# A change to a kernel

A Trainium2 kernel in Tile for eight cores. Each change is traced through the code before it is run; then its result is given, and at the end why.

## The inputs

From the reference program:

~~~python
D_MODEL = 1024
BATCH = 1
SEQ = 512
DEPTH = 2
GRID_W = 64
CTX_LEN = 256
N_MIXERS = 4
NORM_EPS = 1e-6
ROPE_THETA = 10000.0
HEAD_DIM = 64
BLOCK = 128
NEG_INF = -1e30
DIFF_HEADS = D_MODEL // (2 * HEAD_DIM)
DIFF_V_DIM = 2 * HEAD_DIM
DIFF_QK_WIDTH = 2 * DIFF_HEADS * HEAD_DIM
DIFF_V_WIDTH = DIFF_HEADS * DIFF_V_DIM
SHORT_CONV_W = 3
WIN_Q_HEADS = D_MODEL // HEAD_DIM
WIN_KV_HEADS = 4
WIN_GROUP = WIN_Q_HEADS // WIN_KV_HEADS
WINDOW = 128
SPAN = BLOCK + 2 * WINDOW
CONF_CONV_W = 31
D_FF = -(-(8 * D_MODEL) // (3 * 256)) * 256
kernel_name = "hybrid_interleaved_diffusion_block"
_drawn_inputs = setup_float32
def setup_float32(seed: int = 0) -> dict:
    key = jax.random.key(0)
    keys = iter(jax.random.split(key, 48))
    def nrm(shape, std):
        return jax.random.normal(next(keys), shape, jnp.float32) * std
    def gain(shape):
        return 1.0 + nrm(shape, 0.05)
    d = D_MODEL
    n_a, n_b, n_c, n_d = (_n_layers_of(k) for k in range(N_MIXERS))
    return {
        "x": nrm((BATCH, SEQ, d), 1.0),
        "c": nrm((BATCH, d), 1.0),
        "ctx": nrm((BATCH, CTX_LEN, d), 1.0),
        "c_ctx": nrm((d,), 1.0),
        "ada_w": nrm((DEPTH, d, 6 * d), 0.5 * d ** -0.5),
        "ada_b": nrm((DEPTH, 6 * d), 0.02),
        "norm1": gain((DEPTH, d)),
        "norm2": gain((DEPTH, d)),
        "ffn_w_gate_up": nrm((DEPTH, d, 2 * D_FF), d ** -0.5),
        "ffn_w_down": nrm((DEPTH, D_FF, d), D_FF ** -0.5),
        "diff_w_qkv": nrm((n_a, d, 2 * DIFF_QK_WIDTH + DIFF_V_WIDTH), d ** -0.5),
        "diff_w_o": nrm((n_a, DIFF_V_WIDTH, d), DIFF_V_WIDTH ** -0.5),
        "diff_q_norm": gain((n_a, HEAD_DIM)),
        "diff_k_norm": gain((n_a, HEAD_DIM)),
        "diff_lam_q1": nrm((n_a, HEAD_DIM), 0.1),
        "diff_lam_k1": nrm((n_a, HEAD_DIM), 0.1),
        "diff_lam_q2": nrm((n_a, HEAD_DIM), 0.1),
        "diff_lam_k2": nrm((n_a, HEAD_DIM), 0.1),
        "diff_subln": gain((n_a, DIFF_V_DIM)),
        "sc_w_in": nrm((n_b, d, 3 * d), d ** -0.5),
        "sc_conv_w": nrm((n_b, SHORT_CONV_W, d), SHORT_CONV_W ** -0.5),
        "sc_w_out": nrm((n_b, d, d), d ** -0.5),
        "win_w_qkv": nrm((n_c, d, (WIN_Q_HEADS + 2 * WIN_KV_HEADS) * HEAD_DIM), d ** -0.5),
        "win_w_o": nrm((n_c, d, d), d ** -0.5),
        "win_q_norm": gain((n_c, HEAD_DIM)),
        "win_k_norm": gain((n_c, HEAD_DIM)),
        "win_sink": nrm((n_c, WIN_Q_HEADS), 0.5),
        "cf_w_pw1": nrm((n_d, d, 2 * d), d ** -0.5),
        "cf_b_pw1": nrm((n_d, 2 * d), 0.01),
        "cf_dw_w": nrm((n_d, CONF_CONV_W, d), CONF_CONV_W ** -0.5),
        "cf_dw_b": nrm((n_d, d), 0.01),
        "cf_ln_g": gain((n_d, d)),
        "cf_ln_b": nrm((n_d, d), 0.01),
        "cf_w_pw2": nrm((n_d, d, d), d ** -0.5),
        "cf_b_pw2": nrm((n_d, d), 0.01),
    }
def setup_float32(seed=0):
    import zlib
    import numpy as np
    out = dict(_drawn_inputs(seed))
    spreads = {}
    factors = {'diff_q_norm': 8.0,
     'diff_k_norm': 8.0,
     'diff_lam_q1': 200.0,
     'diff_lam_k1': 3.383,
     'diff_lam_q2': 3.51,
     'diff_subln': 4.124,
     'norm2': 3.703}
    for name, (base, spread) in spreads.items():
        noise = np.random.default_rng([zlib.crc32(name.encode()), seed]).standard_normal(out[name].shape)
        drawn = base * np.exp(spread * noise) if base else spread * noise
        out[name] = jnp.asarray(drawn.astype(out[name].dtype))
    for name, factor in factors.items():
        out[name] = (out[name] * factor).astype(out[name].dtype)
    return out
def setup_inputs():
    return {k: jnp.asarray(v).astype(jnp.bfloat16) for k, v in setup_float32(0).items()}
~~~

## The kernel

This version passes the check below. Parts that the changes do not touch are left out, as marked.

~~~python
from contextlib import ExitStack
import math
import numpy as np
import ml_dtypes
import concourse.bass as bass
from concourse import mybir
BF = mybir.dt.bfloat16
F32 = mybir.dt.float32
HF = mybir.dt.float16
ACT = mybir.ActivationFunctionType
ALU = mybir.AluOpType
AX = mybir.AxisListType
ENG = mybir.EngineType
NOSYNC = mybir.DependencyInfo(mybir.DependencyClass.NoSync, mybir.DependencyReason.DATA)
SYNC = mybir.DependencyInfo(mybir.DependencyClass.Sync, mybir.DependencyReason.DATA)
P = 128
NC = 8
GROUPS = [list(range(NC))]
EPS = 1e-6
LAM_INIT = 0.2
TAB_LE = "natural_log_exp_and_others"
TAB_SILU = "silu_and_others"
def input_shard_spec():
    return {"ffn_w_down": (None, ("core_a", "core_b", "hbm"), None)}
# ... lines 25 to 41 left out
def kernel(tc, ins, outs):
    with tc.manual_schedule(engines={ENG.PE, ENG.Activation, ENG.DVE}):
        _body(tc, ins, outs)
def _body(tc, ins, outs):
# ... lines 46 to 56 left out
    def T(shape, dt, name):
        return pools[0].tile(shape, dt, name=name, tag=name)
    def K(shape, dt, name):
        return sb.tile(shape, dt, name=name)
    def after(inst, prev, kind=NOSYNC):
        tc.add_manual_dep(inst.ins, prev.ins.name, kind, reason="order")
    gates = {}
    def gate(name, inst):
        for l in gates.get(name, ()):
            after(l, inst, SYNC)
    queue = []
    def ld(dst, src, win=None, lim=3):
        l = nc.sync.dma_start(out=dst, in_=src)
        if queue:
            after(l, queue[-1])
        if len(queue) >= lim:
            after(l, queue[-lim], SYNC)
        queue.append(l)
        if win:
            gates.setdefault(win, []).append(l)
        return l
    def kp(src):
        return src.rearrange("(k p) c -> p k c", p=P)
    xa = T([P, 6, 1024], BF, "xa")
    own = T([96, 1024], BF, "own")
    cm = K([P, 4, P], BF, "cm")
    ada0 = T([P, 8, 256], BF, "ada0")
    cr = T([16, P], BF, "cr")
    va = T([112, P], BF, "va")
    vb = T([21, P], BF, "vb")
    ct = T([P, 2, 64], F32, "ct")
    wqkv = T([P, 8, 384], BF, "wqkv")
    W = ins["diff_w_qkv"][0]
# ... lines 90 to 98 left out
    nc.scalar.dma_start(out=ct[:], in_=ct_d[:])
    ld(own[0:64], ins["x"][0, bass.ds(pid * 64, 64), :], lim=99)
    ld(own[64:96], ins["ctx"][0, bass.ds(pid * 32, 32), :], lim=99)
    ld(ada0[:], kp(ins["ada_w"][0][:, bass.ds(pid * 256, 256)]), lim=99)
    nc.gpsimd.dma_start(out=va[0:16], in_=ins["norm1"].rearrange("l (k p) -> (l k) p", p=P))
    nc.gpsimd.dma_start(out=va[16:112], in_=ins["ada_b"].rearrange("l (k p) -> (l k) p", p=P))
    nc.gpsimd.dma_start(out=vb[0:16], in_=ins["norm2"].rearrange("l (k p) -> (l k) p", p=P))
    nc.gpsimd.dma_start(out=vb[16:17], in_=ins["diff_subln"][:])
    nc.gpsimd.dma_start(out=vb[17:18].rearrange("o (a c) -> o a c", a=2), in_=ins["diff_q_norm"][0:1, :].unsqueeze(1).broadcast_to([1, 2, 64]))
    nc.gpsimd.dma_start(out=vb[18:19].rearrange("o (a c) -> o a c", a=2), in_=ins["diff_k_norm"][0:1, :].unsqueeze(1).broadcast_to([1, 2, 64]))
    for j, n in enumerate(("diff_lam_q1", "diff_lam_q2", "diff_lam_k1", "diff_lam_k2")):
        nc.gpsimd.dma_start(out=vb[19 + j // 2:20 + j // 2, 64 * (j % 2):64 * (j % 2) + 64], in_=ins[n][0:1, :])
    for i in (2, 3):
        ld(xa[:, i:i + 1, :], xsrc[:, i:i + 1, :], lim=99)
    for i in range(2):
        ld(xa[:, 4 + i:5 + i, :], csrc[:, i:i + 1, :])
    def qk_cols(j):
        for m in range(2):
            c0 = (1 - j) * 128 + 64 * m
            ld(wqkv[:, :, c0:c0 + 64], kp(W[:, bass.ds(pid * 64 + (j * 1024 + m * 512), 64)]), lim=4)
# ... lines 119 to 130 left out
    def load_gu(l, win=None):
        g = wgu[l]
        for j in range(4):
            for q in range(2):
                ld(g[:, 2 * j:2 * j + 2, q * 352:(q + 1) * 352],
                   kp(ins["ffn_w_gate_up"][l][256 * j:256 * j + 256, bass.ds(pid * 352 + q * 2816, 352)]), win)
    def load_d(l, win=None):
        for j in range(3):
            w = 96 if j == 2 else 128
            ld(wd[l][0:w, j, :], ins["ffn_w_down"][l][j * P:j * P + w, :], win)
# ... lines 141 to 157 left out
    load_d(1, "B")
    ident, perm, bones, ones = (cm[:, j, :] for j in range(4))
    epst = K([P, 2], F32, "epst")
    nc.vector.memset(epst[:, 0:1], EPS)
    nc.vector.memset(epst[:, 1:2], -math.log(8.0))
    zz = K([P, 512], BF, "zz")
    nc.vector.memset(zz[:], 0.0)
    wp = [None]
    def warm(n, w=512, pw=None):
        if pw is None:
            pw = wp[0].tile([P, 512], F32, name="pw", tag="bk")
        for _ in range(n):
            nc.tensor.matmul(pw[:, 0:w], lhsT=zz[:, 0:P], rhs=zz[:, 0:w], start=True, stop=True)
    def gather(dst, src, pat="R p f -> S p R f"):
        with tc.collective(replica_groups=GROUPS, shared_outs=[dst], sems=1) as cc:
            (s,) = cc.sems
            inc = cc.remote_dma_broadcast_einops(dst, src, remote_sem=s, repeat=pat)
            cc.wait_inc(s, inc, acquire=[dst])
            return cc.last_trigger
    with tc.psum_pool(name="pa", bufs=4) as pa:
        wp[0] = pa
        def bank(name, dt=F32, shape=None, pool=None):
            return (pool or pa).tile(shape or [P, 512], dt, name=name, tag="bk")
        warm(3)
        cs = T([P, 2, 8, 64], F32, "cs")
        exps = []
        for p0 in (0, 32, 64, 96):
            sl = slice(p0, p0 + 32)
            if p0 % 64 == 0:
                src = ct[sl, :, 0:8].unsqueeze(3).broadcast_to([32, 2, 8, 64])
            else:
                src = ct[sl].unsqueeze(2).broadcast_to([32, 2, 8, 64])
            exps.append((cs[sl], src))
        cos, sin = (cs[:, j].rearrange("p r c -> p (r c)") for j in range(2))
        xT = T([P, 8, 512], BF, "xT")
        xcT = T([P, 8, 256], HF, "xcT")
        mA_s = T([P, 4], F32, "mA_s")
        rw_s = T([3, 96], HF, "rw_s")
        rwg = T([3, 8, 96], HF, "rwg")
        mA = T([P, 8, 4], F32, "mA")
        ew = T([3, P], BF, "ew")
        sel = T([3, 1], BF, "sel")
        e2 = T([96, 3], HF, "e2")
        br = [T([3, P], HF, f"br{j}") for j in range(3)]
        nc.vector.memset(ew[:], 64.0 * EPS)
        nc.vector.memset(ew[0:2], 0.0)
        nc.vector.memset(sel[:], 0.0)
        nc.vector.memset(sel[0:2], 1.0)
        nc.vector.memset(e2[:], 0.0)
        for t in br:
            nc.vector.memset(t[:], 0.0)
        pvc = bank("pvc", BF, [P, 1024])
        nc.tensor.transpose(pvc[:, 0:16], cr[:], ident[0:16, 0:16])
        e16 = T([P, 16], F32, "e16")
        nc.scalar.activation(e16[:], pvc[:, 0:16], ACT.Exp, scale=-1.0)
        nc.vector.tensor_scalar(out=e16[:], in0=e16[:], scalar1=1.0, scalar2=None, op0=ALU.add)
        nc.vector.reciprocal(e16[:], e16[:])
        cT = T([P, 2, 8], HF, "cT")
        nc.vector.tensor_tensor(out=cT[:].rearrange("p a k -> p (a k)"), in0=pvc[:, 0:16], in1=e16[:], op=ALU.mult)
        def flip(i, eng):
            px = bank("px", BF, [P, 8, P])
            for k in range(8):
                nc.tensor.transpose(px[:, k, :], xa[:, i, k * P:(k + 1) * P], ident)
            eng(xT[:, :, i * P:(i + 1) * P], px[:])
        flip(0, nc.vector.tensor_copy)
        flip(1, nc.vector.tensor_copy)
        warm(2)
        ss = T([96, 2], F32, "ss")
        junk = T([96, 1024], BF, "junk")
        nc.scalar.activation(junk[:], own[:], ACT.Square, accum_out=ss[:, 0:1])
        nc.scalar.activation(ss[:, 0:1], ss[:, 0:1], ACT.Ln, bias=epst[0:96, 0:1], scale=1.0 / 1024)
        nc.scalar.activation(e2[0:64, 0:1], ss[0:64, 0:1], ACT.Exp, scale=0.5)
        nc.scalar.activation(e2[64:96, 1:2], ss[64:96, 0:1], ACT.Exp, scale=0.5)
        nc.scalar.activation(e2[:, 2:3], ss[:, 0:1], ACT.Exp, scale=1.0)
        ss = T([96, 2], F32, "ss")
        junk = T([96, 1024], BF, "junk")
        nc.scalar.activation(junk[:], own[:], ACT.Square, accum_out=ss[:, 0:1])
        nc.scalar.activation(ss[:, 0:1], ss[:, 0:1], ACT.Ln, bias=epst[0:96, 0:1], scale=1.0 / 1024)
        nc.scalar.activation(e2[0:64, 0:1], ss[0:64, 0:1], ACT.Exp, scale=0.5)
        nc.scalar.activation(e2[64:96, 1:2], ss[64:96, 0:1], ACT.Exp, scale=0.5)
        nc.scalar.activation(e2[:, 2:3], ss[:, 0:1], ACT.Exp, scale=1.0)
        flip(1, nc.vector.tensor_copy)
        warm(1)
        pv = bank("pv", BF, [P, 1024])
        nc.tensor.transpose(pv[:, 0:112], va[:], ident[0:112, 0:112])
        vaT = K([P, 112], F32, "vaT")
        nc.vector.tensor_copy(vaT[:], pv[:, 0:112])
        n1T, abT = vaT[:, 0:16], vaT[:, 16:112]
        pv2 = bank("pv2", BF, [P, 1024])
        nc.tensor.transpose(pv2[:, 0:21], vb[:], ident[0:21, 0:21])
        vbT = K([P, 21], F32, "vbT")
        nc.vector.tensor_copy(vbT[:], pv2[:, 0:21])
        vcT = K([P, 3], F32, "vcT")
        n2T = vbT[:, 0:16]
        subT, qnT, knT, cwT = vbT[:, 16:17], vbT[:, 17:18], vbT[:, 18:19], vcT[:]
        prow = bank("prow")
        nc.tensor.matmul(prow[0:3, 0:96], lhsT=e2[:], rhs=ident[0:96, 0:96], start=True, stop=True)
        nc.scalar.copy(rw_s[:], prow[0:3, 0:96])
        pm = bank("pm")
        for j in range(2):
            for k in range(8):
                nc.tensor.matmul(pm[:, 2 * j:2 * j + 2], lhsT=ada0[:, k, j * 128:(j + 1) * 128], rhs=cT[:, :, k],
                                 start=(k == 0), stop=(k == 7))
        nc.vector.tensor_copy(mA_s[:], pm[:, 0:4])
        warm(1)
        with tc.collective(replica_groups=GROUPS, shared_outs=[mA[:], rwg[:]], sems=2) as cc:
            for j, (dst, src) in enumerate(((mA, mA_s), (rwg, rw_s))):
                inc = cc.remote_dma_broadcast_einops(dst[:], src[:], remote_sem=cc.sems[j], repeat="R p f -> S p R f")
                cc.wait_inc(cc.sems[j], inc, acquire=[dst[:]])
        for dst, src in exps:
            nc.gpsimd.tensor_copy(dst, src)
        flip(2, nc.scalar.copy)
        flip(3, nc.vector.tensor_copy)
        warm(3)
        mAv = mA[:, :, 0:4].rearrange("p r (j c) -> p r j c", c=2)
        sh1 = T([P, 4, 2, 2], HF, "sh1")
        S1 = T([P, 4, 2, 2], F32, "S1")
        def ab(src):
            return src.rearrange("p (r j) -> p r j", j=2).unsqueeze(3).broadcast_to([P, 4, 2, 2])
        nc.vector.tensor_tensor(out=S1[:], in0=mAv[:, 4:8], in1=ab(abT[:, 8:16]), op=ALU.add)
        nc.vector.scalar_tensor_tensor(out=S1[:], in0=S1[:], scalar=1.0, in1=ab(n1T[:, 0:8]), op0=ALU.add, op1=ALU.mult)
        nc.vector.tensor_tensor(out=sh1[:], in0=mAv[:, 0:4], in1=ab(abT[:, 0:8]), op=ALU.add)
        for h in range(2):
            px = bank("px", BF, [P, 4, 256])
            for k in range(4):
                for i in range(2):
                    nc.tensor.transpose(px[:, k, i * P:(i + 1) * P], xa[:, 4 + i, (4 * h + k) * P:(4 * h + k + 1) * P], ident)
            for k in range(4 * h, 4 * h + 4):
                S = S1[:, k // 2, k % 2, 1:2]
                if h:
                    nc.scalar.activation(xcT[:, k, :], px[:, k % 4, :], ACT.Copy, scale=S)
                else:
                    nc.vector.tensor_scalar(out=xcT[:, k, :], in0=px[:, k % 4, :], scalar1=S, scalar2=None, op0=ALU.mult)
        warm(2)
        Wl = T([P, 8, 384], HF, "Wl")
        def fold(eng, dst, lo, k, c):
            S = S1[:, k // 2, k % 2, c:c + 1]
            if eng is nc.scalar:
                nc.scalar.activation(dst, wqkv[:, k, lo:lo + 128], ACT.Copy, scale=S)
            else:
                eng.tensor_scalar(out=dst, in0=wqkv[:, k, lo:lo + 128], scalar1=S, scalar2=None, op0=ALU.mult)
        kT = T([P, 768], HF, "kT")
        qTs = [T([P, 256], HF, "qTa"), T([P, 256], HF, "qTb")]
        def kstep(pq, w, c0, k, src, n=512, lo=0):
            nc.tensor.matmul(pq[:, 0:n], lhsT=w[:, k, c0:c0 + 128], rhs=src[:, k, lo:lo + n], start=(k == 0), stop=False)
        def rows(lo, hi):
            return rwg[:, lo // 64:hi // 64, 0:64] if lo < 512 else rwg[:, :, 64:96]
        def v3(ap, lo):
            return ap.rearrange("p (r t) -> p r t", t=64 if lo < 512 else 32)
        def shift(pq, j, lo, hi):
            nc.tensor.matmul(v3(pq[:, 0:hi - lo], lo), lhsT=br[j][:], rhs=rows(lo, hi), start=False, stop=True)
        bcs = [T([P, 2], HF, f"bcs{j}") for j in range(3)]
        pbs = {}
        def brow(j):
            pbs[j] = p_ = bank("pbr")
            for k in range(8):
                nc.tensor.matmul(p_[:, 0:2], lhsT=wqkv[:, k, j * 128:(j + 1) * 128], rhs=sh1[:, k // 2, k % 2, :], start=(k == 0), stop=(k == 7))
            nc.scalar.copy(bcs[j][:], p_[:, 0:2])
        def brow2(j):
            nc.tensor.matmul(pbs[j][0:2, 128:256], lhsT=bcs[j][:], rhs=ident, start=True, stop=True)
            nc.scalar.copy(br[j][0:2, :], pbs[j][0:2, 128:256])
        brow(0)
        for k in range(8):
            fold(nc.vector, Wl[:, k, 0:128], 0, k, 0)
        for k in (4, 5):
            fold(nc.scalar, Wl[:, k, 128:256], 128, k, 0)
        pqk = pg.tile([P, 1024], F32, name="pqk", tag="S")
        for k in range(8):
            kstep(pqk, Wl, 0, k, xT)
            if k == 5:
                brow2(0)
        shift(pqk, 0, 0, 512)
        sqk = T([P, 512], BF, "sqk")
        nc.scalar.activation(sqk[:], pqk[:, 0:512], ACT.Square)
        pqc = pg.tile([P, 1024], F32, name="pqc", tag="S")
        brow(1)
        for k in range(8):
            kstep(pqc, wqkv, 0, k, xcT, 256)
            if k == 5:
                brow2(1)
        shift(pqc, 0, 512, 768)
        lam = K([P, 8], F32, "lam")
        lq = T([P, 2], F32, "lq")
        onef = T([P, P], F32, "onef")
        nc.gpsimd.memset(onef[:], 1.0)
        nc.gpsimd.memset(lq[:], 0.0)
        for j in range(2):
            sl = slice(64 * j, 64 * j + 64)
            nc.gpsimd.tensor_tensor(out=lq[sl, j:j + 1], in0=vbT[sl, 19:20], in1=vbT[sl, 20:21], op=ALU.mult)
        nlam, Li, nlL, epsL = lam[:, 2:3], lam[:, 4:5], lam[:, 5:6], lam[:, 6:7]
        g08 = K([P, 1], F32, "g08")
        def lam_ops():
            nc.vector.scalar_tensor_tensor(out=nlam, in0=lam[:, 1:2], scalar=-LAM_INIT, in1=lam[:, 0:1], op0=ALU.add, op1=ALU.subtract)
            nc.vector.scalar_tensor_tensor(out=lam[:, 3:4], in0=nlam, scalar=-1.0, in1=nlam, op0=ALU.mult, op1=ALU.max)
            nc.vector.tensor_scalar(out=lam[:, 3:4], in0=lam[:, 3:4], scalar1=1.0, scalar2=None, op0=ALU.max)
            nc.vector.reciprocal(Li, lam[:, 3:4])
            nc.vector.tensor_tensor(out=nlL, in0=nlam, in1=Li, op=ALU.mult)
            nc.vector.scalar_tensor_tensor(out=epsL, in0=Li, scalar=EPS, in1=Li, op0=ALU.mult, op1=ALU.mult)
            nc.vector.tensor_scalar(out=g08[:], in0=subT, scalar1=1.0 - LAM_INIT, scalar2=None, op0=ALU.mult)
        def head_sq(pq, lo, n, nm):
            sq = T([P, n], BF, "sq" + nm)
            nc.scalar.activation(sq[:], pq[:, lo:lo + n], ACT.Square)
            return sq
        def head_uv(pq, lo, n, gain, nm, tlo=0):
            u = T([P, n], HF, "u" + nm)
            v = T([P, n], HF, "v" + nm)
            for t, tab in ((u, cos), (v, sin)):
                nc.vector.scalar_tensor_tensor(out=t[:], in0=pq[:, lo:lo + n], scalar=gain, in1=tab[:, tlo:tlo + n], op0=ALU.mult, op1=ALU.mult)
            return u, v
        def head_sum(lo, n, nm, sq):
            pss = bank("pss" + nm)
            nc.tensor.matmul(v3(pss[:, 0:n], lo), lhsT=ew[:], rhs=rows(lo, lo + n), start=True, stop=False)
            nc.tensor.matmul(pss[:, 0:n], lhsT=bones, rhs=sq[:], start=False, stop=True)
            return pss
        def head_r(n, nm, pss, bias):
            r = T([P, n], F32, "r" + nm)
            nc.scalar.activation(r[:], pss[:, 0:n], ACT.Ln, scale=1.0 / 64)
            nc.scalar.activation(r[:], r[:], ACT.Exp, scale=-0.5, bias=bias)
            return r
        def head_rope(n, nm, uv):
            pr = bank("pr" + nm)
            nc.tensor.matmul(pr[:, 0:n], lhsT=ident, rhs=uv[0][:], start=True, stop=False)
            nc.tensor.matmul(pr[:, 0:n], lhsT=perm, rhs=uv[1][:], start=False, stop=True)
            return pr
        rt = T([P, 6], F32, "rt")
        rwt = T([3, 768], HF, "rwt")
        nc.gpsimd.tensor_copy(v3(rwt[:, 0:512], 0), rows(0, 512))
        nc.gpsimd.tensor_copy(v3(rwt[:, 512:768], 512), rows(512, 768))
        for k in range(4):
            fold(nc.vector, Wl[:, k, 128:256], 128, k, 0)
        for k in (6, 7):
            fold(nc.gpsimd, Wl[:, k, 128:256], 128, k, 0)
        for k in range(8):
            fold(nc.gpsimd, Wl[:, k, 256:384], 256, k, 0)
        sqc = head_sq(pqc, 0, 256, "c")
        pssk = head_sum(0, 512, "k", sqk)
        pqa = bank("pqa")
        for k in range(8):
            kstep(pqa, Wl, 128, k, xT, 256, 0)
        shift(pqa, 1, 0, 256)
        uvk = head_uv(pqk, 0, 512, knT, "k")
        rk = head_r(512, "k", pssk, 0.0)
        sq0 = head_sq(pqa, 0, 256, "qa")
        uv0 = head_uv(pqa, 0, 256, qnT, "qa")
        pssc = head_sum(512, 256, "c", sqc)
        prk = head_rope(512, "k", uvk)
        pss0 = head_sum(0, 256, "qa", sq0)
        pr0 = head_rope(256, "qa", uv0)
        rc = head_r(256, "c", pssc, 0.0)
        r0_ = head_r(256, "qa", pss0, epst[:, 1:2])
        nc.vector.tensor_tensor(out=kT[:, 0:512], in0=prk[:], in1=rk[:], op=ALU.mult)
        nc.vector.scalar_tensor_tensor(out=kT[:, 512:768], in0=pqc[:, 0:256], scalar=knT, in1=rc[:], op0=ALU.mult, op1=ALU.mult)
        nc.vector.tensor_tensor(out=qTs[0][:], in0=pr0[:, 0:256], in1=r0_[:], op=ALU.mult)
        cTk = K([P, 8], HF, "cTk")
        nc.gpsimd.tensor_copy(cTk[:], cT[:, 0, :])
        mB_s = T([P, 4], F32, "mB_s")
        mB = K([P, 8, 4], F32, "mB")
        spools = [pg, pg]
        scount = [0]
        def stile(nm, dt=F32):
            p_ = spools[scount[0] % 3]
            scount[0] += 1
            return p_.tile([P, 1024 if dt is F32 else 2048], dt, name=nm, tag="S")
        st = {}
        def s_mm(i, m):
            if m == 0:
                st[i] = dict(sm=T([P, 8], F32, f"sm{i}"), dd=T([P, 2, P], BF, f"dd{i}"), e=[], S=[])
            S = stile("S")
            st[i]["S"].append(S)
            for lo, hi in ((0, 512), (512, 768)):
                nc.tensor.matmul(S[:, lo:hi], lhsT=qTs[i // 2][64 * m:64 * m + 64, (i % 2) * P:(i % 2 + 1) * P], rhs=kT[64 * m:64 * m + 64, lo:hi],
                                 start=True, stop=True)
        def s_max(i, m):
            nc.vector.tensor_reduce(out=st[i]["sm"][:, m:m + 1], in_=st[i]["S"][m][:, 0:768], axis=AX.X, op=ALU.max, negate=True)
        def s_exp(i, m):
            sm = st[i]["sm"]
            e = T([P, 768], BF, f"e{i % 2}_{m}")
            nc.scalar.activation(e[:], st[i]["S"][m][:, 0:768], ACT.Exp, bias=sm[:, m:m + 1], scale=1.0, accum_out=sm[:, 2 + m:3 + m])
            st[i]["e"].append(e)
        s_mm(0, 0)
        s_max(0, 0)
        s_exp(0, 0)
        s_mm(0, 1)
        s_max(0, 1)
        s_exp(0, 1)
        pmm = bank("pmm")
        for j in range(4):
            for k in range(8):
                nc.tensor.matmul(pmm[:, 64 * j:64 * j + 64], lhsT=ada1a[:, k, j * 128:(j + 1) * 128],
                                 rhs=cT[:, 0, k:k + 1].broadcast_to([P, 64]), start=(k == 0), stop=(k == 7))
        brow(2)
        pl = bank("pl")
        for i in range(6):
            nc.tensor.matmul(pl[:, 256 + i:257 + i], lhsT=rwt[:, i * P:(i + 1) * P], rhs=sel[:], start=True, stop=True)
        nc.tensor.matmul(pl[:, 264:266], lhsT=onef[:], rhs=lq[:], start=True, stop=True)
        brow2(2)
        nc.scalar.copy(mB_s[:], pmm[:, 0:256].rearrange("p (j o) -> p j o", o=64)[:, :, 0])
        gather(mB[:], mB_s[:])
        nc.scalar.activation(lam[:, 0:2], pl[:, 264:266], ACT.Exp)
        plt = T([P, 6], F32, "plt")
        nc.scalar.copy(plt[:], pl[:, 256:262])
    oTn = K([P, 512], BF, "oTn")
    oall = K([P, 8, 64], BF, "oall")
    mB1 = K([P, 8, 6], F32, "mB1")
    nag0 = [K([P, 8, 2, 64], BF, f"nag0{q}") for q in range(4)]
    nag0r = K([P, 8, 64], F32, "nag0r")
    mod0 = K([P, 4, 8], F32, "mod0")
    S2a = K([P, 8], F32, "S2a")
    sh2a = K([P, 8], HF, "sh2a")
    h0 = K([P, 8, 64], F32, "h0")
    dw = K([P, 3, P], BF, "dw")
    b0 = K([P, 8], F32, "b0")
    mB1_s = K([P, 6], F32, "mB1_s")
    COLS = [(0, 128), (128, 256), (256, 352)]
    GU = [(352 * h + c0, 352 * h + c1) for h in range(2) for c0, c1 in COLS]
    def col_mm(pb_, w, tiles, sh):
        for j, (c0, c1) in enumerate(tiles):
            for k in range(8):
                nc.tensor.matmul(pb_[0:c1 - c0, 64 * j:64 * j + 64], lhsT=w[:, k, c0:c1], rhs=sh[:, k:k + 1].broadcast_to([P, 64]),
                                 start=(k == 0), stop=(k == 7))
    def col_take(pb_, n, b):
        cols = pb_[:, 0:384].rearrange("p (j o) -> p j o", o=64)[:, :, 0]
        if n == 6:
            for lo in (0, 3):
                nc.vector.tensor_copy(b[:, lo:lo + 2], cols[:, lo:lo + 2])
                nc.vector.tensor_copy(b[0:96, lo + 2:lo + 3], cols[0:96, lo + 2:lo + 3])
        else:
            nc.vector.tensor_copy(b[:, 0:n], cols[:, 0:n])
    ro = T([P, 512], F32, "ro")
    osq = T([P, 512], BF, "osq")
    with tc.psum_pool(name="pb", bufs=1, reuse_waits="tile") as pb, tc.psum_pool(name="pb1", bufs=1, reuse_waits="tile") as pb1:
        def scores(i, m):
            s_mm(i, m)
            s_max(i, m)
            s_exp(i, m)
        def weights(i):
            sm = st[i]["sm"]
            nc.vector.reciprocal(sm[:, 4:6], sm[:, 2:4])
            for mm in range(2):
                (nc.gpsimd if mm and i < 3 else nc.vector).tensor_scalar(out=st[i]["dd"][:, mm, :], in0=ident, scalar1=sm[:, 4 + mm:5 + mm],
                                        scalar2=(Li if mm == 0 else nlL), op0=ALU.mult, op1=ALU.mult)
        def combine(i):
            pt = pb1.tile([P, 512], F32, name="pt", tag="pt")
            for kt in range(6):
                d = pt[:, kt * P:(kt + 1) * P] if kt < 4 else py[:, (kt - 4) * P:(kt - 3) * P]
                for m in range(2):
                    nc.tensor.matmul(d, lhsT=st[i]["e"][m][:, kt * P:(kt + 1) * P], rhs=st[i]["dd"][:, m, :],
                                     start=(m == 0), stop=(m == 1))
            st[i]["pt"] = pt
            st[i]["at"] = T([P, 6, P], BF, f"at{i % 2}")
        def evac_a(i):
            nc.scalar.copy(st[i]["at"][:, 0:4, :].rearrange("p k q -> p (k q)"), st[i]["pt"][:])
        def evac_v(i):
            nc.vector.tensor_copy(st[i]["at"][:, 4:6, :].rearrange("p k q -> p (k q)"), py[:, 0:256])
        def values(i):
            for kt in range(6):
                nc.tensor.matmul(py[:, 256 + (i % 2) * P:384 + (i % 2) * P], lhsT=vv[:, kt, :], rhs=st[i]["at"][:, kt, :],
                                 start=(kt == 0), stop=(kt == 5))
        def keep():
            nc.vector.tensor_copy(o01[:], py[:, 256:512])
        def opart(lo):
            return (o01[:] if lo == 0 else py[:, 256:512]), st["pos"][:, 2 * lo:2 * lo + 256]
        def onorm1(lo, hi):
            if lo == 0:
                st["pos"] = stile("pos")
            po, pos = opart(lo)
            nc.scalar.activation(osq[:, lo:hi], po, ACT.Square)
            nc.tensor.matmul(pos, lhsT=ones, rhs=osq[:, lo:hi], start=True, stop=True)
        def onorm2(lo, hi):
            po, pos = opart(lo)
            nc.scalar.activation(ro[:, lo:hi], pos, ACT.Ln, bias=epsL, scale=1.0 / 128)
            nc.scalar.activation(ro[:, lo:hi], ro[:, lo:hi], ACT.Exp, scale=-0.5)
            nc.vector.scalar_tensor_tensor(out=oTn[:, lo:hi], in0=po, scalar=g08[:, 0:1], in1=ro[:, lo:hi], op0=ALU.mult, op1=ALU.mult)
        py = pb1.tile([P, 512], F32, name="py", tag="py")
        o01 = T([P, 256], F32, "o01")
        vv = T([P, 6, P], BF, "vv")
        def vproj(lo, hi):
            for i in range(lo, hi):
                src, o = (xT, 0) if i < 4 else (xcT, 4)
                w = (Wl if i < 4 else wqkv)[:, :, 256:384]
                d = pvv[:, i * P:(i + 1) * P] if i < 4 else py[:, (i - 4) * P:(i - 3) * P]
                for k in range(8):
                    nc.tensor.matmul(d, lhsT=src[:, k, (i - o) * P:(i - o + 1) * P], rhs=w[:, k, :], start=(k == 0), stop=False)
                nc.tensor.matmul(d, lhsT=rwt[:, i * P:(i + 1) * P], rhs=br[2][:], start=False, stop=True)
        spools.append(pb)
        s_mm(1, 0)
        s_max(1, 0)
        s_exp(1, 0)
        pqb = pb1.tile([P, 512], F32, name="pqb", tag="pt")
        for k in range(8):
            kstep(pqb, Wl, 128, k, xT, 256, 256)
        shift(pqb, 1, 256, 512)
        sq1 = head_sq(pqb, 0, 256, "qb")
        uv1 = head_uv(pqb, 0, 256, qnT, "qb", 256)
        nc.vector.reciprocal(rt[:], plt[:, 0:6])
        lam_ops()
        weights(0)
        s_mm(1, 1)
        s_max(1, 1)
        nc.tensor.matmul(v3(py[:, 0:256], 256), lhsT=ew[:], rhs=rows(256, 512), start=True, stop=False)
        nc.tensor.matmul(py[:, 0:256], lhsT=bones, rhs=sq1[:], start=False, stop=True)
        r1 = head_r(256, "qb", py, epst[:, 1:2])
        for h in range(2):
            nc.tensor.matmul(py[:, 256:512], lhsT=ident if h == 0 else perm, rhs=uv1[h][:], start=(h == 0), stop=(h == 1))
        pvv = pb1.tile([P, 512], F32, name="pvv", tag="pt")
        vproj(0, 4)
        nc.vector.tensor_tensor(out=qTs[1][:], in0=py[:, 256:512], in1=r1[:], op=ALU.mult)
        vproj(4, 6)
        for i in range(6):
            src = pvv[:, i * P:(i + 1) * P] if i < 4 else py[:, (i - 4) * P:(i - 3) * P]
            if i > 3:
                nc.scalar.activation(vv[:, i, :], src, ACT.Copy, scale=rt[:, i:i + 1])
            else:
                nc.vector.tensor_scalar(out=vv[:, i, :], in0=src, scalar1=rt[:, i:i + 1], scalar2=None, op0=ALU.mult)
        s_exp(1, 1)
        s_mm(2, 0)
        s_max(2, 0)
        combine(0)
        evac_a(0)
        s_exp(2, 0)
        weights(1)
        evac_v(0)
        s_mm(2, 1)
        s_max(2, 1)
        s_exp(2, 1)
        s_mm(3, 0)
        combine(1)
        evac_a(1)
        s_max(3, 0)
        s_exp(3, 0)
        values(0)
        weights(2)
        evac_v(1)
        s_mm(3, 1)
        s_max(3, 1)
        s_exp(3, 1)
        nc.vector.tensor_tensor(out=mod0[:].rearrange("p b c -> p (b c)"), in0=mB[:].rearrange("p r j -> p (r j)"), in1=abT[:, 16:48], op=ALU.add)
        nc.vector.scalar_tensor_tensor(out=S2a[:], in0=mod0[:, 2, :], scalar=1.0, in1=n2T[:, 0:8], op0=ALU.add, op1=ALU.mult)
        nc.vector.tensor_copy(sh2a[:], mod0[:, 1, :])
        values(1)
        keep()
        combine(2)
        pbm = stile("pbm")
        col_mm(pbm, wgu[0], GU, sh2a)
        evac_v(2)
        evac_a(2)
        weights(3)
        combine(3)
        onorm1(0, 256)
        evac_a(3)
        evac_v(3)
        onorm2(0, 256)
        values(2)
        values(3)
        pxo = stile("pxo", BF)
        for k in range(8):
            nc.tensor.transpose(pxo[:, k * 64:(k + 1) * 64], own[0:64, k * P:(k + 1) * P], ident[0:64, 0:64])
        nc.tensor.transpose(pxo[:, 512:515], vc[:], ident[0:3, 0:3])
        onorm1(256, 512)
        for j in range(6):
            for k in range(8):
                nc.tensor.matmul(pbm[:, 512 + 64 * j:576 + 64 * j], lhsT=ada1b[:, k, j * 128:(j + 1) * 128],
                                 rhs=cTk[:, k:k + 1].broadcast_to([P, 64]), start=(k == 0), stop=(k == 7))
        onorm2(256, 512)
        col_take(pbm, 6, b0)
        nc.vector.tensor_copy(mB1_s[:], pbm[:, 512:896].rearrange("p (j o) -> p j o", o=64)[:, :, 0])
        nc.vector.tensor_copy(h0[:].rearrange("p k t -> p (k t)"), pxo[:, 0:512])
        nc.vector.tensor_copy(vcT[:], pxo[:, 512:515])
        for j in range(3):
            nc.gpsimd.tensor_scalar(out=dw[:, j, :], in0=ident, scalar1=vcT[:, j:j + 1], scalar2=1.0, op0=ALU.mult, op1=ALU.mult)
    sp_cm.__exit__(None, None, None)
    pools[0] = es.enter_context(tc.sbuf_pool(name="sl", bufs=1, reuse_waits="tile"))
# ... lines 630 to 633 left out
    def fb(name, dt=F32, shape=None):
        return pf.tile(shape or [P, 512], dt, name=name, tag="bk")
    PAIRS = [(0, 2), (2, 4), (4, 6), (6, 8)]
    AG = "R p f -> S p R f"
    def send(dst, src, sem, a2a=False):
        kw = dict(rearrange="R p S f -> S p R f") if a2a else dict(repeat=AG)
        return box[0].remote_dma_broadcast_einops(dst, src, remote_sem=sem, **kw)
    def flat(t):
        return t[:].rearrange("p r f t -> p r (f t)")
    class Spread:
        def __init__(self, nm, h, S, dst, rdst, sems):
            self.h, self.S, self.dst, self.rdst, self.sems = h, S, dst, rdst, sems
            self.sq = T([P, 8, 64], BF, "nsq")
            self.a = [T([P, 2, 64], BF, f"na{q}") for q in range(4)]
            self.r = T([P, 64], F32, "nr")
            self.n = 0
        def piece(self, q):
            lo, hi = PAIRS[q]
            nc.vector.tensor_tensor(out=self.a[q][:], in0=self.h[:, lo:hi, :], in1=self.S[:, lo:hi].unsqueeze(2).broadcast_to([P, 2, 64]), op=ALU.mult)
            nc.scalar.activation(self.sq[:, lo:hi, :], self.h[:, lo:hi, :], ACT.Square)
            inc = send(flat(self.dst[q]), self.a[q][:].rearrange("p f t -> p (f t)"), self.sems[q])
            box[0].wait_inc(self.sems[q], inc, acquire=[flat(self.dst[q])])
        def add(self, q):
            if q == 0:
                self.pss = pg.tile([P, 512], F32, name="nss", tag="bk")
            for k in range(*PAIRS[q]):
                nc.tensor.matmul(self.pss[:, 0:64], lhsT=ones, rhs=self.sq[:, k, :], start=(self.n == 0), stop=(self.n == 7))
                self.n += 1
        def close(self):
            nc.scalar.activation(self.r[:], self.pss[:, 0:64], ACT.Ln, bias=epst[:, 0:1], scale=1.0 / 1024)
            nc.scalar.activation(self.r[:], self.r[:], ACT.Exp, scale=-0.5)
            inc = send(self.rdst[:], self.r[:], self.sems[4])
            self.trigger = box[0].last_trigger
            box[0].wait_inc(self.sems[4], inc, acquire=[self.rdst[:]])
            self.rall = self.rdst[:].rearrange("p r t -> p (r t)")
    def out_proj(w, act_in, hin, gate_, hn, sp_):
        for q in range(4):
            py = fb("py", shape=[P, 2, 64])
            for j, f in enumerate(range(*PAIRS[q])):
                for k in range(8):
                    nc.tensor.matmul(py[:, j, :], lhsT=w[:, k, f * P:(f + 1) * P], rhs=act_in[:, k, :], start=(k == 0), stop=(k == 7))
            for j, f in enumerate(range(*PAIRS[q])):
                nc.vector.scalar_tensor_tensor(out=hn[:, f, :], in0=py[:, j, :], scalar=gate_[:, f:f + 1],
                                               in1=hin[:, f, :], op0=ALU.mult, op1=ALU.add)
            sp_.piece(q)
            if q:
                sp_.add(q - 1)
    def col_bias(w, tiles, sh, nm):
        pb_ = fb("pbias")
        col_mm(pb_, w, tiles, sh)
        b = T([P, 8], F32, "bias" + nm)
        col_take(pb_, len(tiles), b)
        return b
    def ffn(l, sp_, bias, g2, rcv, rsems, fin, mid, between):
# ... lines 688 to 690 left out
        def mmu(j, ks):
            c0, c1 = GU[j]
            for k in ks:
                nc.tensor.matmul(pgs[j][0:c1 - c0, :], lhsT=wgu[l][:, k, c0:c1], rhs=sp_.dst[k // 2][:, :, k % 2, :],
                                 start=(k == 0), stop=(k == 7))
# ... lines 696 to 700 left out
        for j in range(3):
# ... lines 702 to 704 left out
            sg = T([P, 512], BF, f"sg{j}")
            nc.scalar.activation(sg[0:w], t[0:w], ACT.Silu, bias=bias[0:w, j:j + 1])
            u = T([P, 512], F32, f"tu{j % 2}")
            nc.vector.tensor_tensor(out=u[0:w], in0=pgs[3 + j][0:w], in1=rall[0:w], op=ALU.mult)
            a = T([P, 512], BF, f"act{j}")
            nc.vector.scalar_tensor_tensor(out=a[0:w], in0=u[0:w], scalar=bias[0:w, 3 + j:4 + j], in1=sg[0:w], op0=ALU.add, op1=ALU.mult)
            act.append((a, w))
        if l == 0:
# ... lines 713 to 715 left out
        def mm(pd, ft, j):
            a, w = act[j]
            nc.tensor.matmul(pd[:], lhsT=wd[l][0:w, j, ft * P:(ft + 1) * P], rhs=a[0:w], start=(j == 0), stop=(j == 2))
        def evac(pd, ft):
            dst = snd[ft // 2][:, :, ft % 2, :]
            src = pd[:].rearrange("p (s t) -> p s t", s=8)
            if ft % 2 == 1:
                nc.scalar.activation(dst, src, ACT.Copy, scale=g2[:, ft:ft + 1])
            else:
                nc.vector.tensor_scalar(out=dst, in0=src, scalar1=g2[:, ft:ft + 1], scalar2=None, op0=ALU.mult)
        def summed(q):
            pr = fb("prs", shape=[P, 2, 64])
            for r in range(8):
                nc.tensor.matmul(pr[:], lhsT=ident, rhs=rcv[q][:, r, :, :], start=(r == 0), stop=(r == 7))
            return pr
        pds = [pg.tile([P, 512], F32, name="pd", tag="bk") for _ in range(2)] + [fb("pd") for _ in range(2)]
# ... lines 732 to 735 left out
        for ft in range(8):
# ... lines 737 to 744 left out
            if ft % 2:
                q = ft // 2
                incs.append(send(flat(rcv[q]), snd[q][:].rearrange("p s f t -> p s (f t)"), rsems[q], True))
                box[0].wait_inc(rsems[q], incs[q], acquire=[flat(rcv[q])])
            if ft == 6:
# ... lines 750 to 754 left out
    def fresh(pool, nm):
        return ([pool([P, 8, 2, 64], BF, f"{nm}{q}") for q in range(4)], pool([P, 8, 64], F32, f"{nm}r"))
# ... lines 757 to 761 left out
    with tc.collective(replica_groups=GROUPS, shared_outs=[oall[:], mB1[:], nag0r[:]] + [flat(t) for t in nag0], sems=7) as cc:
        box[0] = cc
        inc = send(oall[:], oTn[:].rearrange("p (s t) -> p s t", s=8), cc.sems[0], True)
        cc.wait_inc(cc.sems[0], inc, acquire=[oall[:]])
        gate("O", cc.last_trigger)
# ... lines 767 to 772 left out
        gate("A", sp0.trigger)
    nc.vector.tensor_tensor(out=mod1[:].rearrange("p b c -> p (b c)"), in0=mB1[:].rearrange("p r j -> p (r j)"), in1=abT[:, 48:96], op=ALU.add)
    nc.vector.scalar_tensor_tensor(out=S1b[:], in0=mod1[:, 1, :], scalar=1.0, in1=n1T[:, 8:16], op0=ALU.add, op1=ALU.mult)
    nc.vector.scalar_tensor_tensor(out=S2b[:], in0=mod1[:, 4, :], scalar=1.0, in1=n2T[:, 8:16], op0=ALU.add, op1=ALU.mult)
    for j, src in enumerate((0, 3)):
        nc.vector.tensor_copy(shb[:, j, :], mod1[:, src, :])
# ... lines 779 to 787 left out
    with tc.collective(replica_groups=GROUPS, shared_outs=outs_, sems=23) as cc:
# ... lines 789 to 792 left out
        def mid0():
            bcv.append(col_bias(win, [(0, 128), (128, 256), (256, 384)], shb[:, 0, :], "c"))
        def fin0(q, pr):
            lo, hi = PAIRS[q]
            nc.vector.tensor_tensor(out=h2[:, lo:hi, :], in0=pr[:], in1=h1[:, lo:hi, :], op=ALU.add)
            sp1.piece(q)
            if q:
                sp1.add(q - 1)
        pcv = []
        def mmc(j, ks):
            for k in ks:
                nc.tensor.matmul(pcv[j][:], lhsT=win[:, k, j * P:(j + 1) * P], rhs=nag1[k // 2][:, :, k % 2, :], start=(k == 0), stop=(k == 7))
        def between0(q):
            if q == 3:
                pcv.extend(fb(f"pcv{j}") for j in range(3))
                for j in (1, 2, 0):
                    mmc(j, range(0, 2))
# ... lines 810 to 821 left out
        csb = T([P, 512], F32, "csb")
        nc.scalar.activation(csb[:], tcv[:], ACT.Identity, bias=bcv[:, 1:2])
        tuv = T([P, 512], F32, "tuv")
        nc.vector.tensor_tensor(out=tuv[:], in0=pcv[2][:], in1=rall, op=ALU.mult)
# ... lines 826 to 832 left out
        for hf in range(2):
# ... lines 834 to 837 left out
            nc.vector.scalar_tensor_tensor(out=gg[:, c], in0=tb[:, c], scalar=bcv[:, 0:1], in1=pcc[:, 0:256], op0=ALU.add, op1=ALU.mult)
        inc = send(gall[:], gg[:].rearrange("p (s t) -> p s t", s=8), sm_[9], True)
        cc.wait_inc(sm_[9], inc, acquire=[gall[:]])
        b1 = col_bias(wgu[1], GU, shb[:, 1, :], "1")
        sp2 = Spread("2", h3, S2b, nag2, nag2r, sm_[10:15])
        out_proj(wout, gall, h2, mod1[:, 2, :], h3, sp2)
        warm(2)
        sp2.add(3)
        sp2.close()
# ... lines 847 to 849 left out
        def out_piece(q):
            pot = fb("pot", BF, [P, 1024])
            for k in range(*PAIRS[q]):
                nc.tensor.transpose(pot[0:64, (k % 2) * P:(k % 2 + 1) * P], hb[:, k, :], ident)
            (nc.vector.tensor_copy if q % 2 else nc.scalar.copy)(obs[q][:], pot[0:64, 0:256])
            oinc.append(send(oas[q][:], obs[q][:], sm_[19 + q]))
        def fin1(q, pr):
            lo, hi = PAIRS[q]
            nc.vector.tensor_tensor(out=hb[:, lo:hi, :], in0=pr[:], in1=h3[:, lo:hi, :], op=ALU.add)
            if q:
                out_piece(q)
        def between1(q):
            if q == 1:
                out_piece(0)
# ... lines 864 to 870 left out
~~~

## The check

Each version is built for the chip and then run in the instruction-level simulator with its race detector on. The run must end, and the outputs must be finite and agree with the reference within bounds. A version can fail by a data race, a semaphore race, a deadlock, NaN or inf, wrong values, a read of memory that it has not written, or a refusal by the build. The simulator fills memory that was never written with NaN and refuses most reads of bytes that still belong to an earlier tile. Tile gives a tile its slot at its first write; tiles of one tag take their slots in the order in which the code first writes them, while other ready work may be reordered; a deadlock over slots is found when the kernel is built. The race detector takes semaphore waits and drains, with what follows from them, as order. Queue order serves between TensorE's matmuls and transposes, except in the row-tile case below; on another engine it does not order a compute instruction's write after an earlier compute instruction's read, whatever the distance. It also counts as data races, when nothing orders them, two engines on one PSUM bank and 32-partition quadrant, reads included; two matmuls from different row tiles of one tiling mode into one bank and quadrant; and two Pool instructions in which different Q7 cores both read or both write the same 16 partitions, the cores being counted from each operand's start partition. A wait on an engine's compute instruction covers its earlier compute instructions. Most reads of SBUF or PSUM bytes last written under another tensor's name are refused, padding included.

## Change 1, to the kernel above

~~~diff
--- before.py
+++ after.py
@@ -229,27 +229,6 @@
         nc.scalar.activation(e2[0:64, 0:1], ss[0:64, 0:1], ACT.Exp, scale=0.5)
         nc.scalar.activation(e2[64:96, 1:2], ss[64:96, 0:1], ACT.Exp, scale=0.5)
         nc.scalar.activation(e2[:, 2:3], ss[:, 0:1], ACT.Exp, scale=1.0)
-        ss = T([96, 2], F32, "ss")
-        junk = T([96, 1024], BF, "junk")
-        nc.scalar.activation(junk[:], own[:], ACT.Square, accum_out=ss[:, 0:1])
-        nc.scalar.activation(ss[:, 0:1], ss[:, 0:1], ACT.Ln, bias=epst[0:96, 0:1], scale=1.0 / 1024)
-        nc.scalar.activation(e2[0:64, 0:1], ss[0:64, 0:1], ACT.Exp, scale=0.5)
-        nc.scalar.activation(e2[64:96, 1:2], ss[64:96, 0:1], ACT.Exp, scale=0.5)
-        nc.scalar.activation(e2[:, 2:3], ss[:, 0:1], ACT.Exp, scale=1.0)
-        flip(1, nc.vector.tensor_copy)
-        warm(1)
-        pv = bank("pv", BF, [P, 1024])
-        nc.tensor.transpose(pv[:, 0:112], va[:], ident[0:112, 0:112])
-        vaT = K([P, 112], F32, "vaT")
-        nc.vector.tensor_copy(vaT[:], pv[:, 0:112])
-        n1T, abT = vaT[:, 0:16], vaT[:, 16:112]
-        pv2 = bank("pv2", BF, [P, 1024])
-        nc.tensor.transpose(pv2[:, 0:21], vb[:], ident[0:21, 0:21])
-        vbT = K([P, 21], F32, "vbT")
-        nc.vector.tensor_copy(vbT[:], pv2[:, 0:21])
-        vcT = K([P, 3], F32, "vcT")
-        n2T = vbT[:, 0:16]
-        subT, qnT, knT, cwT = vbT[:, 16:17], vbT[:, 17:18], vbT[:, 18:19], vcT[:]
         prow = bank("prow")
         nc.tensor.matmul(prow[0:3, 0:96], lhsT=e2[:], rhs=ident[0:96, 0:96], start=True, stop=True)
         nc.scalar.copy(rw_s[:], prow[0:3, 0:96])
@@ -264,6 +243,18 @@
             for j, (dst, src) in enumerate(((mA, mA_s), (rwg, rw_s))):
                 inc = cc.remote_dma_broadcast_einops(dst[:], src[:], remote_sem=cc.sems[j], repeat="R p f -> S p R f")
                 cc.wait_inc(cc.sems[j], inc, acquire=[dst[:]])
+        pv = bank("pv", BF, [P, 1024])
+        nc.tensor.transpose(pv[:, 0:112], va[:], ident[0:112, 0:112])
+        vaT = K([P, 112], F32, "vaT")
+        nc.vector.tensor_copy(vaT[:], pv[:, 0:112])
+        n1T, abT = vaT[:, 0:16], vaT[:, 16:112]
+        pv2 = bank("pv2", BF, [P, 1024])
+        nc.tensor.transpose(pv2[:, 0:21], vb[:], ident[0:21, 0:21])
+        vbT = K([P, 21], F32, "vbT")
+        nc.vector.tensor_copy(vbT[:], pv2[:, 0:21])
+        vcT = K([P, 3], F32, "vcT")
+        n2T = vbT[:, 0:16]
+        subT, qnT, knT, cwT = vbT[:, 16:17], vbT[:, 17:18], vbT[:, 18:19], vcT[:]
         for dst, src in exps:
             nc.gpsimd.tensor_copy(dst, src)
         flip(2, nc.scalar.copy)
@@ -336,6 +327,7 @@
             if k == 5:
                 brow2(1)
         shift(pqc, 0, 512, 768)
+        brow(2)
         lam = K([P, 8], F32, "lam")
         lq = T([P, 2], F32, "lq")
         onef = T([P, P], F32, "onef")
@@ -395,6 +387,7 @@
         for k in range(8):
             kstep(pqa, Wl, 128, k, xT, 256, 0)
         shift(pqa, 1, 0, 256)
+        brow2(2)
         uvk = head_uv(pqk, 0, 512, knT, "k")
         rk = head_r(512, "k", pssk, 0.0)
         sq0 = head_sq(pqa, 0, 256, "qa")
@@ -434,28 +427,25 @@
             e = T([P, 768], BF, f"e{i % 2}_{m}")
             nc.scalar.activation(e[:], st[i]["S"][m][:, 0:768], ACT.Exp, bias=sm[:, m:m + 1], scale=1.0, accum_out=sm[:, 2 + m:3 + m])
             st[i]["e"].append(e)
-        s_mm(0, 0)
-        s_max(0, 0)
-        s_exp(0, 0)
-        s_mm(0, 1)
-        s_max(0, 1)
-        s_exp(0, 1)
+        pl = bank("pl")
+        for i in range(6):
+            nc.tensor.matmul(pl[:, 256 + i:257 + i], lhsT=rwt[:, i * P:(i + 1) * P], rhs=sel[:], start=True, stop=True)
+        nc.tensor.matmul(pl[:, 264:266], lhsT=onef[:], rhs=lq[:], start=True, stop=True)
+        nc.scalar.activation(lam[:, 0:2], pl[:, 264:266], ACT.Exp)
+        nc.vector.reciprocal(rt[:], pl[:, 256:262])
         pmm = bank("pmm")
         for j in range(4):
             for k in range(8):
                 nc.tensor.matmul(pmm[:, 64 * j:64 * j + 64], lhsT=ada1a[:, k, j * 128:(j + 1) * 128],
                                  rhs=cT[:, 0, k:k + 1].broadcast_to([P, 64]), start=(k == 0), stop=(k == 7))
-        brow(2)
-        pl = bank("pl")
-        for i in range(6):
-            nc.tensor.matmul(pl[:, 256 + i:257 + i], lhsT=rwt[:, i * P:(i + 1) * P], rhs=sel[:], start=True, stop=True)
-        nc.tensor.matmul(pl[:, 264:266], lhsT=onef[:], rhs=lq[:], start=True, stop=True)
-        brow2(2)
+        s_mm(0, 0)
+        s_max(0, 0)
+        s_mm(0, 1)
+        s_max(0, 1)
+        s_exp(0, 0)
         nc.scalar.copy(mB_s[:], pmm[:, 0:256].rearrange("p (j o) -> p j o", o=64)[:, :, 0])
         gather(mB[:], mB_s[:])
-        nc.scalar.activation(lam[:, 0:2], pl[:, 264:266], ACT.Exp)
-        plt = T([P, 6], F32, "plt")
-        nc.scalar.copy(plt[:], pl[:, 256:262])
+        s_exp(0, 1)
     oTn = K([P, 512], BF, "oTn")
     oall = K([P, 8, 64], BF, "oall")
     mB1 = K([P, 8, 6], F32, "mB1")
@@ -542,17 +532,15 @@
         spools.append(pb)
         s_mm(1, 0)
         s_max(1, 0)
-        s_exp(1, 0)
         pqb = pb1.tile([P, 512], F32, name="pqb", tag="pt")
         for k in range(8):
             kstep(pqb, Wl, 128, k, xT, 256, 256)
         shift(pqb, 1, 256, 512)
         sq1 = head_sq(pqb, 0, 256, "qb")
+        s_exp(1, 0)
         uv1 = head_uv(pqb, 0, 256, qnT, "qb", 256)
-        nc.vector.reciprocal(rt[:], plt[:, 0:6])
+        s_mm(1, 1)
         lam_ops()
-        weights(0)
-        s_mm(1, 1)
         s_max(1, 1)
         nc.tensor.matmul(v3(py[:, 0:256], 256), lhsT=ew[:], rhs=rows(256, 512), start=True, stop=False)
         nc.tensor.matmul(py[:, 0:256], lhsT=bones, rhs=sq1[:], start=False, stop=True)
@@ -560,21 +548,22 @@
         for h in range(2):
             nc.tensor.matmul(py[:, 256:512], lhsT=ident if h == 0 else perm, rhs=uv1[h][:], start=(h == 0), stop=(h == 1))
         pvv = pb1.tile([P, 512], F32, name="pvv", tag="pt")
-        vproj(0, 4)
+        vproj(0, 3)
         nc.vector.tensor_tensor(out=qTs[1][:], in0=py[:, 256:512], in1=r1[:], op=ALU.mult)
-        vproj(4, 6)
+        weights(0)
+        s_exp(1, 1)
+        s_mm(2, 0)
+        s_max(2, 0)
+        vproj(3, 6)
+        s_exp(2, 0)
         for i in range(6):
             src = pvv[:, i * P:(i + 1) * P] if i < 4 else py[:, (i - 4) * P:(i - 3) * P]
             if i > 3:
                 nc.scalar.activation(vv[:, i, :], src, ACT.Copy, scale=rt[:, i:i + 1])
             else:
                 nc.vector.tensor_scalar(out=vv[:, i, :], in0=src, scalar1=rt[:, i:i + 1], scalar2=None, op0=ALU.mult)
-        s_exp(1, 1)
-        s_mm(2, 0)
-        s_max(2, 0)
         combine(0)
         evac_a(0)
-        s_exp(2, 0)
         weights(1)
         evac_v(0)
         s_mm(2, 1)
~~~

### Trace

1. The diff, hunk by hunk.
 - Hunk 1 removes a second run of the `ss`/`junk`/`e2` block, a second `flip(1)`, a `warm(1)`, and the `pv`/`pv2` transposes with `vaT`, `vbT` and `vcT`.
 - Hunk 2 puts the `pv`/`pv2` block back after the collective on `mA`/`rwg` (`bk` tag, pool `pa`, 4 slots).
 - Hunk 3 moves `brow(2)` to after `shift(pqc, ...)`.
 - Hunk 4 moves `brow2(2)` to after `shift(pqa, ...)`.
 - Hunk 5 moves `pl` ahead of `pmm`, reads it with `nc.vector.reciprocal(rt[:], pl[:, 256:262])`, drops `plt`, and reorders the first scores.
 - Hunk 6 puts `s_exp(1, 0)` after `sq1`, drops the old `reciprocal`, and moves `s_mm(1, 1)` and `weights(0)`.
 - Hunk 7 splits `vproj` as 0..2 and 3..5, and puts `weights(0)`, `s_exp(1, 1)`, `s_mm(2, 0)`, `s_max(2, 0)` and `s_exp(2, 0)` before the `vv` copies and `combine(0)`. It touches tags `e0_0` and `pt`, and tile `py`.

2. Hunk 1: is anything lost with the duplicates? The remaining run writes `ss`, `junk` and all of `e2` used: columns 0 and 1 over the zero memset, column 2 whole. `flip(1)` already ran once before, so `xT[:, :, 128:256]` is written. Nothing reads a removed tile's contents.

3. Hunk 2: does anything read `vaT` or `vbT` between the old place and the new one? `prow` reads `e2` and `ident`; `pm` reads `ada0` and `cT`; the collective reads `mA_s` and `rw_s`. The first reader of `abT` and `n1T` is the `S1`/`sh1` group, after the new place. The first of `vbT` is the `lq` product. `vcT` is only written later, from `pxo`. All names are defined before use.

4. Hunks 3 and 4: can `pbr` for j=2 exhaust the four `bk` slots? The tiles in order are pbr2, pssk, pqa, then `brow2(2)`, then pssc, prk. Pssc takes the fourth slot. Prk wants pbr2's slot, freed by the copy `br[2][0:2, :]`, which precedes `head_r` for k on ScalarE and whose matmul precedes pssc on TensorE. Pss0 wants pssk's slot, read by the Ln of `rk`, issued earlier. Pr0 wants pqa's, read by `sq0` and `uv0`, both issued earlier and neither needing pr0. No cycle. The operands `sh1`, `wqkv[:, :, 256:384]` and `bcs[2]` are written by then: the `wqkv` load is a DMA without a dependence on this point in the printed lines. `br[2]` was zeroed before rows 0 and 1 are filled.

5. Hunk 5: two engines read bank `pl`, ScalarE columns 264:266 and VectorE columns 256:262. The Trainium skill's PSUM page says read against read on one bank and quadrant collides. Tile serialises a same-bank pair of two engines within one tensor, and `pl` is one tensor, so the pair is ordered. Pl takes pssc's slot (freed by `rc`) and pmm takes prk's (freed by the `kT` product). `rwt` and `lq` come from Pool, complete before by tracked dependence. `rt` is written on all 6 columns and later read by `vv`.

6. Hunk 6: `weights(0)` needs `sm[:, 2:4]` from `s_exp(0, 0)` and `s_exp(0, 1)`, plus `Li`/`nlL` from `lam_ops()`; both are earlier. `s_mm(1, 1)` is `scount` 3, `spools[0]`, reusing a `pg` S tile read by `s_exp(0, ·)`, already issued. `s_mm(2, 0)` is count 4, again `pg`, and `qTs[1]` is written just before by VectorE. These hold.

7. Hunk 7: which slot does `s_exp(2, 0)` write? The line is `e = T([P, 768], BF, f"e{i % 2}_{m}")`, so i=2, m=0 gives tag `e0_0`, the same as i=0, m=0. For i=1 the tag is `e1_0`, so `s_exp(1, 0)` is free. The line that opens the first `pools[0]` is left out; `T` uses `tag=name`, and the code alternates by hand with `i % 2`, as it does for `at{i % 2}`, which fits one slot per tag, as the later pool `sl` has with `bufs=1`.

8. With one slot, who must release `e0_0` of i=0? Its readers are in `combine(0)`: `lhsT=st[i]["e"][m][:, kt * P:(kt + 1) * P]` for kt 0 to 5. The last reads, kt=4 and kt=5, write `d = py[:, (kt - 4) * P:(kt - 3) * P]`, columns 0:256 of `py`. Before the change `s_exp(2, 0)` stood after `combine(0)` and `evac_a(0)`; now it stands ahead of both.

9. What do kt=4 and kt=5 wait for? `vproj(3, 6)` puts rows i=4 and 5 into `py[:, 0:256]`. The copies for `i > 3` read them: `nc.scalar.activation(vv[:, i, :], src, ACT.Copy, scale=rt[:, i:i + 1])`. The overwrite by `combine(0)` must follow those ScalarE reads.

10. ScalarE is in `manual_schedule`, so its order is the written one: `s_exp(1, 1)`, `s_exp(2, 0)`, `vv` i=4, `vv` i=5, `evac_a(0)`. Then `s_exp(2, 0)` waits for the release of `e0_0`, which waits for `combine(0)` at kt=4 and 5, which waits for `vv` i=4 and 5, which stand behind `s_exp(2, 0)` in the ScalarE order. The cycle closes on every schedule, as the ScalarE order is fixed. The VectorE copies of i=0..3 release `pvv` for `pt` and do not break it.

11. Could the cycle be avoided by a second slot? Two slots per tag would make the `i % 2` names pointless, and would double every large tile of that pool. The unseen line is the only doubt.

12. Weighing: data races close under Tile's tracking, and the bank order of steps 4 and 5 holds. The slot cycle of step 10 is certain given one slot per tag, and is met when the kernel is built. The forecast is a deadlock over the `e0_0` slot between ScalarE and TensorE.

Verdict before the run: it deadlocks (chance of passing: 5 in 100).

### Result

The version deadlocked.

~~~text
concourse.bass_interp.DeadlockException: Deadlock detected!
Tile e0_0_732 (needed by I-733, InstActivation from kernel.py::428) is waiting for a slot of tag 'e0_0' (without tag= or offset=, a tile's tag is its name) of pool 'sp' (bufs=1); all of that tag's slots are held by e0_0_587.
If the tiles on a line above must be live at the same time, raise bufs= for their tag or give some of them another tag.
Core 0, ins I-182, InstDMACopy from kernel.py::69 deadlocked waiting for instruction I-1009, InstRemoteDMABroadcastHostgenTriggerAnt from kernel.py::629 to complete in instruction I-182
Core 0, ins I-183, InstDMACopy from kernel.py::69 deadlocked waiting for instruction I-1009, InstRemoteDMABroadcastHostgenTriggerAnt from kernel.py::629 to complete in instruction I-183
Core 0, ins I-183, InstDMACopy from kernel.py::69 deadlocked waiting for instruction I-182, InstDMACopy from kernel.py::69 to start in instruction I-183
Core 0, ins I-184, InstDMACopy from kernel.py::69 deadlocked waiting for instruction I-183, InstDMACopy from kernel.py::69 to start in instruction I-184
Core 0, ins I-186, InstDMACopy from kernels/tile_own_13cd8
~~~

## Trying a fix

Step 10 found this cycle: activation I-733 at line 428 needs `e0_0_732`, while `e0_0_587` holds the only slot of tag `e0_0` in `sp` (bufs=1). Loads I-182 to I-184 and trigger I-1009 are stuck downstream; the message is cut. Only `s_exp(2, 0)` must return behind `combine(0)`.

~~~diff
--- before.py
+++ after.py
@@ -556,5 +556,4 @@
         s_max(2, 0)
         vproj(3, 6)
-        s_exp(2, 0)
         for i in range(6):
             src = pvv[:, i * P:(i + 1) * P] if i < 4 else py[:, (i - 4) * P:(i - 3) * P]
@@ -565,4 +564,5 @@
         combine(0)
         evac_a(0)
+        s_exp(2, 0)
         weights(1)
         evac_v(0)
~~~

ScalarE now reaches the `vv` copies for i = 4 and 5 without needing `e0_0`, so `combine(0)` can finish and release the slot. The early `s_mm(2, 0)` keeps its `pg` slot a little longer; the next `pg` score, `s_mm(3, 0)`, takes the slot that `s_exp(1, 1)` frees. No tile or byte is added. The risk left is a race elsewhere in the change that the deadlock hid, such as around the moved `pl` reads. Chance of passing: 87 in 100.

The patched version passed the check.

The run confirms that this one move frees the build of the slot cycle and that no second fault was hidden; it was not run on a chip. The patch cures the fault. It gives up the placing of `s_exp(2, 0)` before the `vv` copies. "Only `s_exp(2, 0)` must return" is too strong: the message also offers another tag or more `bufs=`. The forecast's `pg` slots rest on a left-out pool line, so they are likely.

## Why change 1 failed

The rule is one live tile per slot of a tag: with bufs=1, a new tile's first write waits for the last use, read or write, of the tile that holds the slot. It comes from the message and from `T`, which passes `tag=name`. Before the change `s_exp(2, 0)` stood after `combine(0)` and `evac_a(0)`, so the readers never waited on ScalarE work queued behind it.

On a chip. The build stops while the instructions are being ordered, so no program exists and nothing reaches a chip.

The trace in hindsight. Steps 7 to 10 decided it, and they hold. Step 7 inferred one slot from a left-out pool line, and step 11 kept that as "the only doubt"; the message settles it.

In step 6 the counts 3 and 4 for `s_mm(1, 1)` and `s_mm(2, 0)` give the indices 0 and 1, both `pg`. The early `s_mm(2, 0)` and `s_max(2, 0)` stay in the patched version, which passed: the exp alone was placed too early.

To carry over. When an exp or similar producer is moved ahead of the consumer of an earlier tile and the tag has bufs=1, compute its tag for both indices and find the tile whose slot it takes: the previous tile of that tag. Check that no use of that tile waits, directly or through other engines, on work queued behind the producer on the same manually ordered engine.
